# A change to a kernel

A Trainium2 kernel in raw Bass. Each change is traced through the code before it is run; then its result is given, and at the end why.

## The inputs

From the reference program:

~~~python
D_MODEL = 1024
BATCH = 1
SEQ = 1024
DEPTH = 1
CTX_LEN = 256
GRID_W = 64
GDN_HEADS = 4
GDN_DK = 128
GDN_DV = 128
GDN_CONV = 5
GDN_CHUNK = 64
DIFF_HEADS = 4
DIFF_DK = 64
DIFF_DV = 2 * DIFF_DK
Q_BLOCK = 128
ROPE_THETA = 10000.0
D_MIX = GDN_HEADS * GDN_DV + DIFF_HEADS * DIFF_DV
GDN_QK = GDN_HEADS * GDN_DK
GDN_QKV = 2 * GDN_QK + GDN_HEADS * GDN_DV
GDN_Z = GDN_HEADS * GDN_DV
GDN_GATES = 2 * GDN_HEADS
GDN_COLS = GDN_QKV + GDN_Z + 2 * GDN_GATES
DIFF_QK = DIFF_HEADS * 2 * DIFF_DK
DIFF_COLS = 2 * DIFF_QK + DIFF_HEADS * DIFF_DV
IN_COLS = GDN_COLS + DIFF_COLS
MOE_GROUPS = 4
EXPERTS_PER_GROUP = 8
N_EXPERTS = MOE_GROUPS * EXPERTS_PER_GROUP
TOPK_IN_GROUP = 2
D_EXPERT = 512
EXPERT_BLOCK = 128
LN_EPS = 1e-5
NORM_EPS = 1e-6
kernel_name = 'hybrid_gdn_diffattn_hmoe_block'
~~~

The reference program's inputs, by name, type and shape:

~~~text
x: float32 [1, 1024, 1024]
c: float32 [1, 1024]
ctx: float32 [1, 256, 1024]
c_ctx: float32 [1024]
w_ada: float32 [1, 1024, 6144]
b_ada: float32 [1, 6144]
w_in: float32 [1, 1024, 3600]
conv_w: float32 [1, 5, 1536]
gdn_a_log: float32 [1, 2, 4]
gdn_dt_bias: float32 [1, 2, 4]
gdn_norm_w: float32 [1, 128]
diff_lambda: float32 [1, 4, 64]
diff_norm_w: float32 [1, 128]
w_out: float32 [1, 1024, 1024]
ln1_g: float32 [1, 1024]
ln1_b: float32 [1, 1024]
w_router_group: float32 [1, 1024, 4]
b_router_group: float32 [1, 4]
w_router_expert: float32 [1, 1024, 32]
b_router_expert: float32 [1, 32]
w_expert_gate: float32 [1, 32, 1024, 512]
w_expert_up: float32 [1, 32, 1024, 512]
w_expert_down: float32 [1, 32, 512, 1024]
ln2_g: float32 [1, 1024]
ln2_b: float32 [1, 1024]
~~~

## The kernel

This version passes the check below. Parts that the changes do not touch are left out, as marked.

~~~python
import math
from contextlib import ExitStack, contextmanager
import numpy as np
import concourse.bass as bass
from concourse import mybir
F32 = mybir.dt.float32
I32 = mybir.dt.int32
F32R = mybir.dt.float32r
ALU = mybir.AluOpType
ACT = mybir.ActivationFunctionType
AX = mybir.AxisListType.X
P = 128
D = 1024
KD = D // P
SEQ, CTX = 1024, 256
TL, TC = SEQ // P, CTX // P
TT = TL + TC
TOK = SEQ + CTX
# ... lines 19 to 21 left out
NC = 512
CONV = 5
NMOD = 6 * D
NG, NE, EG = 4, 32, 8
DE = 512
SUB = 32
SUBS = P // SUB
QUADS = 2 * SEQ // P + NE // SUBS
BLOCKS = QUADS * SUBS
RANKS = BLOCKS + 4
PLAN_EXPERT, PLAN_QUADS, PLAN_EXPERTS, PLAN_BLOCKS = 0, NE, NE + 1, NE + 2
PLAN = PLAN_BLOCKS + 1
# ... lines 34 to 39 stand in the diff
LN_EPS, NORM_EPS = 1e-5, 1e-6
LAM_INIT = 0.8 - 0.6 * math.exp(0.0)
GDN_GATES_AT = 4 * HD
DIFF_AT = GDN_GATES_AT + 16
TAIL_AT = [DIFF_AT + HD, DIFF_AT, DIFF_AT + 2 * HD, 3 * HD]
BIG = 1.0e30
GATE_KINDS = 5
G_DECAY, G_NEGC, G_EGC, G_ETOT, G_TAIL = range(GATE_KINDS)
LEVELS32 = 5
class Link:
    def __init__(self, eng, sem):
        self.eng, self.sem, self.base, self.n = eng, sem, 0, 0
# ... lines 52 to 66 left out
class Machine:
    def __init__(self, nc, dram):
        self.nc, self.dram = nc, dram
        self.top, self.limit = 16512, 229312
        self.high = 229312 - 4 * (H * TOK + TT * HD + TT * 16)
        self.psum = nc.alloc_psum_tensor("psum", [P, 8 * NC], F32)
        self.keep = {}
    def sb(self, name, shape, dt=F32):
        size = 4 * int(np.prod(shape[1:]))
        t = self.nc.alloc_sbuf_tensor_at(name, shape, dt, offset=self.top)
        self.top += -(-size // 32) * 32
        assert self.top <= self.limit, f"{name} ends at {self.top}"
        return t
    def bank(self, b, n=NC, at=0):
        return self.psum[:, b * NC + at:b * NC + at + n]
    def sem(self, name, lasting=False):
        s = self.nc.alloc_semaphore(name)
        if not lasting:
            self.phase_sems.append(s)
        return s
    def scratch(self, name, shape, dt=F32):
        self.dram[name] = self.nc.dram_tensor(name, shape, dt, kind="Internal").ap()
        return self.dram[name]
def split_product(nc, out, x, w, first, final):
    for n, (a, b) in enumerate(((x[0], w[0]), (x[1], w[0]), (x[0], w[1]))):
        last = nc.tensor.matmul(out, a, b, start=(first and n == 0), stop=(final and n == 2))
    return last
def one(ap, i):
    return ap[bass.ds(i, 1)]
# ... lines 96 to 99 left out
def layer_norm_stats(nc, dve, link, st, mv, src, plain=False):
    for c in range(2):
        last = nc.vector.bn_stats(st[:, c, :], src[:, c * NC:(c + 1) * NC])
    link(last, plain=plain)
# ... lines 104 to 107 left out
class Modulation:
    def __init__(self, m, g, bank, ring, part):
        self.m, self.g, self.bank, self.ring, self.part = m, g, bank, ring, part
        self.loaded = [m.sem(f"ada_loaded{g}_{u}") for u in range(len(ring))]
        self.product, self.kept, self.turned, self.cols_kept = (
            m.sem(f"ada_{n}{g}") for n in ("product", "kept", "turned", "cols_kept"))
        self.w = m.dram["w_ada"].rearrange("(k p) (g n) -> g k p n", p=P, n=GW)
    def load(self, sp, k):
        u, n = k % len(self.ring), k // len(self.ring)
        if n:
            sp.wait_ge(self.product, k - len(self.ring) + 1)
        sp.dma_start(self.ring[u][:, :], self.w[self.g, k]).then_inc(self.loaded[u], 16)
    def multiply(self, pe, k):
        m, u, n = self.m, k % len(self.ring), k // len(self.ring)
        pe.wait_ge(self.loaded[u], 16 * n + 16)
# ... lines 123 to 130 left out
    def turn(self, pe, chunks, banks):
        m = self.m
        pe.wait_ge(self.kept, 1)
        for j in range(4):
            for c in chunks:
                at = 32 * c
                last = m.nc.tensor.matmul(m.bank(banks[c], 2, 2 * j), self.part[at:at + 32, j * P:(j + 1) * P],
                                          m.keep["ident"][at:at + 32, at:at + 2], start=True, stop=True, tile_position=(at, 0))
        last.then_inc(self.turned, 1)
    def keep_columns(self, dve, chunks, banks, first):
        m, modT = self.m, self.m.keep["modT"]
        dve.wait_ge(self.turned, 1)
        for n, c in enumerate(chunks):
            j = first + 4 * n
            last = m.nc.vector.tensor_copy(modT[:, j:j + 4, :], m.bank(banks[c], 8).rearrange("p (j r) -> p j r", r=2))
        last.then_inc(self.cols_kept, 1)
    def scale_columns(self, dve, scale):
        dve.wait_ge(self.cols_kept, 1)
        here = self.m.keep["modT"][:, scale * KD:(scale + 1) * KD, :]
        return self.m.nc.vector.tensor_scalar(here, here, 1.0, None, ALU.add)
def normed_input(m):
    nc, d = m.nc, m.dram
    mask = m.sb("mask", [P, 7, P])
    m.spare = {"masks": (m.top - 4 * 6 * P, m.top)}
    modT = m.sb("modT", [P, 5 * KD, 2])
# ... lines 156 to 158 left out
    m.keep.update(mask=mask, modT=modT, ident=mask[:, 0, :], ones=mask[:, 1, :], tri=[mask[:, 2, :], mask[:, 3, :]],
                  before=mask[:, 4, :], neg=[mask[:, 5, :], mask[:, 6, :]])
    m.keep.update(small=small, eps_ln=small[:, 68:69], eps_norm=small[:, 69:70])
    ident = m.keep["ident"]
    m.scratch("mod_rows", [6, D])
# ... lines 164 to 186 left out
    loaded = [m.sem(f"x_loaded{u}") for u in range(TT)]
# ... lines 188 to 199 left out
    with nc.Block() as block:
        @block.sync
        def _(sp):
            def load(t):
                sp.dma_start(xt[t][:, :], x[t]).then_inc(loaded[t], 16)
            load(0)
            sp.dma_start(craw[:, :, :], d["c_cols"].rearrange("p (k r) -> p k r", r=2)).then_inc(c_loaded, 16)
            sp.dma_start(small[:, :], d["small"]).then_inc(small_loaded, 16)
            load(1)
            sp.dma_start(mask[:, :, :], d["masks"].rearrange("p (s n) -> p s n", n=P)).then_inc(small_loaded, 16)
            for t in range(2, 7):
                load(t)
            for k in range(KD):
                if k < 3:
                    load(7 + k)
                ada.load(sp, k)
# ... lines 216 to 223 left out
        def _(act):
            def deviation(t):
                act.wait_ge(stats, t + 1)
                nc.scalar.activation(sd[t][:, :], mv[t][:, 1:2], ACT.Sqrt, bias=m.keep["eps_ln"]).then_inc(std, 1)
            def norm(t):
                act.wait_ge(shifted, t + 1)
                nc.scalar.activation(xt[t][:, :], xt[t][:, :], ACT.Identity, scale=sd[t][:, :], bias=nb[t][:, :]).then_inc(normed, 1)
# ... lines 231 to 233 left out
            def modulate(k, dst):
                for r, here in STREAMS:
                    last = nc.scalar.activation(dst[:, here], hT[:, k, here], ACT.Identity,
                                                scale=modT[:, KD + k, r:r + 1], bias=modT[:, k, r:r + 1])
# ... lines 238 to 256 left out
        def _(pe):
            def turn(t):
# ... lines 259 to 262 left out
                for k in range(KD):
                    last = nc.tensor.transpose(turned_x(t, k < LOW_K)[:, k % LOW_K, :], xt[t][:, k * P:(k + 1) * P], ident)
# ... lines 265 to 285 left out
        def _(dve):
            link = Link(dve, own)
            def measure(t):
                dve.wait_ge(loaded[t], 16)
# ... lines 290 to 298 left out
            def modulate(k):
                if k >= 2:
                    dve.wait_ge(rested, k - 1)
                for r, here in STREAMS:
                    last = nc.vector.tensor_scalar(h[k % 2][:, here], hT[:, k, here],
                                                   modT[:, KD + k, r:r + 1], modT[:, k, r:r + 1], ALU.mult, ALU.add)
# ... lines 305 to 323 left out
            for k in range(KD):
                if k in BY_ACT:
                    dve.wait_ge(by_act, BY_ACT.index(k) + 1)
                    src = made[k]
                else:
                    modulate(k)
                    src = h[k % 2]
                dve.wait_ge(headed, k + 1)
                nc.vector.tensor_tensor(hT_rest[:, k, :], src[:, :], hT_head[:, k, :], ALU.subtract).then_inc(rested, 1)
# ... lines 333 to 341 left out
def load_head(m, sp, c):
    if c == 0:
        sp.dma_start(m.keep["cw"][:, :], m.dram["conv_cols"]).then_inc(m.keep["cw_loaded"], 16)
    sp.dma_start(m.keep["wm"][c % 2][:, :, :], m.dram["w_in"][:, c * P:(c + 1) * P].rearrange("(k p) n -> p k n", p=P)
                 ).then_inc(m.keep["wm_loaded"][c % 2], 16)
def load_tail(m, sp, g):
    at, loaded = TAIL_AT[g], m.keep["wt_loaded"][g % 2]
    sp.dma_start(m.keep["wt"][g % 2][:, :, 0:NC], m.dram["w_in"][:, at:at + NC].rearrange("(k p) n -> p k n", p=P)).then_inc(loaded, 16)
    if TAIL_AT[g] == DIFF_AT + 2 * HD:
        gates = m.dram["w_in"][:, GDN_GATES_AT:DIFF_AT].rearrange("(k p) n -> p k n", p=P)
        sp.dma_start(m.keep["wt"][g % 2][:, :, NC:], gates).then_inc(loaded, 16)
# ... lines 353 to 355 left out
def delta_inputs(m):
    nc, d, ident, hT_head, hT_rest = (m.nc, m.dram, m.keep["ident"], m.keep["hT_head"], m.keep["hT_rest"])
# ... lines 358 to 378 left out
    raw = [m.sb(f"raw{u}", [P, TT, P]) for u in range(2)]
# ... lines 380 to 392 left out
    QK = 2 * H
# ... lines 394 to 399 left out
    with nc.Block() as block:
# ... lines 401 to 409 left out
        def _(pool):
# ... lines 411 to 414 left out
            for c in range(PARTS):
                u, h = c % 2, c % H
                if c >= H:
                    pool.wait_ge(normed if c < QK else kept, c + 1)
                    src = nrm[u] if c < QK else raw[u]
                    dst = d["k" if c < QK else "v"][:, :, h * P:(h + 1) * P].rearrange("t p n -> p t n")
                    pool.dma_start(dst, src[:, :, :]).then_inc(tok_stored[u], 16)
# ... lines 422 to 428 left out
        def _(pe):
# ... lines 430 to 439 left out
            def turn(c):
                pe.wait_ge(silued, c + 1)
                pe.wait_ge(kept, c)
                for t in range(tiles(c)):
                    at = t * P + (gap if t >= TL else 0)
                    last = nc.tensor.transpose(m.psum[:, 3 * NC + t * P:3 * NC + (t + 1) * P],
                                               act_out[c % 2][:, at:at + P], ident)
                last.then_inc(turned, 1)
            def turn_back(c):
                pe.wait_ge(normed, c + 1)
                for g, t0 in enumerate(range(0, tiles(c), 4)):
# ... lines 451 to 453 left out
                    for t in range(t0, min(t0 + 4, tiles(c))):
                        last = nc.tensor.transpose(m.bank(6 + n % 2, P, (t - t0) * P), nrm[c % 2][:, t, :], ident)
# ... lines 456 to 477 left out
        def _(act):
            for c in range(PARTS + 1):
# ... lines 480 to 485 left out
                if c < PARTS:
# ... lines 487 to 490 left out
                    if c >= H or c < 2:
                        src = m.psum[:, SEQ:TOK] if c >= H else hT_head[:, 0, SEQ:TOK]
                        nc.scalar.activation(padded[u][:, 2 * gap + SEQ:2 * gap + TOK], src, ACT.Copy)
# ... lines 494 to 509 left out
                if c:
# ... lines 511 to 517 left out
                    nc.scalar.activation(raw[u][:, 0:n, :], m.psum[:, 3 * NC:3 * NC + n * P].rearrange("p (t n) -> p t n", n=P),
                                         ACT.Copy).then_inc(kept, 1)
                    if b < QK:
                        act.wait_ge(summed, b + 1)
                        nc.scalar.activation(sd[:, :], ssq[:, :], ACT.Sqrt, bias=m.keep["eps_norm"]).then_inc(rooted, 1)
        @block.vector
        def _(dve):
# ... lines 525 to 534 left out
            for c in range(PARTS):
# ... lines 536 to 555 left out
                if 1 <= c <= QK:
# ... lines 557 to 563 left out
                    link(nc.vector.tensor_tensor(nrm[u][:, 0:n, :], raw[u][:, 0:n, :], raw[u][:, 0:n, :], ALU.mult))
# ... lines 565 to 573 left out
                    nc.vector.tensor_tensor(nrm[u][:, 0:n, :], raw[u][:, 0:n, :], sd[:, 0:n].unsqueeze(2).to_broadcast([P, n, P]),
                                            ALU.mult).then_inc(normed, 1)
    m.top = top
def token_inputs(m):
    nc, d, ident = m.nc, m.dram, m.keep["ident"]
# ... lines 579 to 602 left out
    g_loaded, g_own, folded, softened, gated, sums, rows_kept, rows_stored_, tailed, exped, exped_e, decayed = (
        m.sem("dg_" + n) for n in ("loaded", "own", "folded", "softened", "gated", "sums", "rows_kept", "rows_stored", "tailed", "exped",
                                   "exped_e", "decayed"))
    K, Q, V, Z = range(4)
    PREPARE = 3
    items = [(g, t) for g in range(4) for t in (FIRST_TILES if g == K else range(TT if g == V else TL))]
    ends = [sum(g <= e for g, _ in items) for e in range(4)]
    turning = ends[Q]
    small_loaded = m.sem("d_small_loaded")
    read, roped, turned, turned_kept = (m.sem("d_" + n) for n in ("read", "roped", "turned", "turned_kept"))
    proj, headed, split = (m.keep["d_" + n] for n in ("proj", "headed", "split"))
    kept, stored = m.sem("d_kept"), m.sem("d_stored")
    at = m.high + 4 * H * TOK
    wa = [nc.alloc_sbuf_tensor_at(f"wa_late{u}", [P, GW], F32, offset=at + 4 * GW * u) for u in range(2)]
    parts = [nc.alloc_sbuf_tensor_at("ada_part_late0", [P, PIECE], F32, offset=at + 4 * 2 * GW),
# ... lines 618 to 623 stand in the diff
    own = m.sem("d_dve_link")
    stores = [(Q, t) for t in range(TL)] + [(Z, t) for t in range(TL)]
    def gate(k, r):
        return gates[:, :, :].rearrange("p t (k r h) -> p t k r h", k=2, r=2)[:, :, k, r, :]
    def span(g):
        return NC + 16 * (g == V)
    def right_bank(n):
        return m.bank((4, 7)[n % 2], NC + 16 - LEFT)
    def in_turn(before, item, after):
        for n, (g, t) in enumerate(items):
            if n == PREPARE + (ends[g - 1] if g else 0) and g + 1 < 4:
                before(g + 1)
            item(n, g, t)
            if 0 <= n - 2 < turning:
                after(n - 2, *items[n - 2])
    with nc.Block() as block:
        @block.sync
        def _(sp):
            sp.dma_start(rope[:, :, :, :], d["rope"].rearrange("(t p) (f n) -> p t f n", p=P, f=2)).then_inc(small_loaded, 16)
            sp.dma_start(rg[:, :, :, :], d["rep_gates"].rearrange("p (w r h) -> p w r h", w=2, r=2)).then_inc(g_loaded, 16)
            def store(n):
                g, t = stores[n]
                if g == Q:
                    sp.wait_ge(turned_kept, ends[K] + t + 1)
# ... lines 648 to 662 stand in the diff
                store(n)
            sp.wait_ge(proj, ends[Q])
            load_tail(m, sp, Z)
            sp.wait_ge(roped, turning)
# ... lines 667 to 673 stand in the diff
                    ahead.load_k(sp, r, s)
            sp.dma_start(ahead.compact[:, :, :], d["compact"].rearrange("p (s n) -> p s n", n=P // 4)).then_inc(ahead.compact_loaded, 16)
            for n in range(TL, 2 * TL):
                store(n)
                if n == TL + 4:
                    sp.wait_ge(rows_kept, 1)
                    sp.dma_start(d["gc_rows"].rearrange("r q n -> q r n"), rows[:, :, :]).then_inc(rows_stored_, 16)
                elif n == TL + 5:
                    sp.wait_ge(rows_stored_, 16)
                    for s in range(2):
                        for r in range(2):
                            ahead.load_row(sp, r, s)
# ... lines 686 to 691 stand in the diff
                for k in range(KD):
                    if part is ada[1] and k < 2:
                        pool.wait_ge(ada[0].product, KD - 1 + k)
                    part.load(pool, k)
            for r in range(2):
                ahead.mask_row(pool, r, 0)
        @block.tensor
        def _(pe):
            def product_in_two(n, x, w, first, final):
                for i, (a, b) in enumerate(((x[0], w[0]), (x[1], w[0]), (x[0], w[1]))):
                    for out, part in ((m.bank(n % 3, LEFT), b[:, 0:LEFT]), (right_bank(n), b[:, LEFT:])):
# ... lines 703 to 741 left out
            def turn(n, g, t):
# ... lines 743 to 745 left out
                for h in range(H):
                    last = nc.tensor.transpose(m.bank(5 + n % 2, P, h * P), rc[:, h * P:(h + 1) * P], ident)
# ... lines 748 to 752 left out
        def _(act):
# ... lines 754 to 765 left out
            def item(n, g, t):
# ... lines 767 to 771 left out
                if g == V and t == 8:
                    act.wait_ge(ada[0].turned, 1)
                    act.wait_ge(rows_stored[0], 32)
                if g == V and t == 9:
                    act.wait_ge(ada[1].turned, 1)
                    act.wait_ge(rows_stored[1], 32)
# ... lines 778 to 789 left out
            def soften():
# ... lines 791 to 795 left out
                nc.scalar.activation(ge[:, :, :, :, :], ge[:, :, :, :, :], ACT.Ln, bias=1.0).then_inc(softened, 1)
# ... lines 797 to 804 left out
            def keep_turned(n, g, t):
                act.wait_ge(turned, n + 1)
                src = m.bank(5 + n % 2)
                if g == K:
                    dst, src = dkT[:, :, t * P:(t + 1) * P], src.rearrange("p (h n) -> p h n", h=H)
                else:
                    free_stage()
                    dst = stage[:, :]
                nc.scalar.activation(dst, src, ACT.Copy).then_inc(turned_kept, 1)
# ... lines 814 to 818 left out
        def _(dve):
# ... lines 820 to 862 left out
            def step_gates():
# ... lines 864 to 867 left out
                for k, dst in ((0, gx[:, B]), (1, gx[:, A])):
                    cp(dst[:, 0, TC:TT, :], gate(k, 0)[:, 0:TL, :])
                    cp(dst[:, 0, 0:TC, :], gate(k, 0)[:, TL:TT, :])
                    for s in range(TT):
                        last = cp(dst[:, 1, s, :], gate(k, 1)[:, TT - 1 - s, :])
# ... lines 873 to 908 left out
class DeltaAhead:
# ... lines 910 to 925 left out
    def load_row(self, sp, r, s):
        row = self.m.dram["gc_rows"][r, s * H:(s + 1) * H, :].rearrange("h n -> (h n)").unsqueeze(0).to_broadcast([P, HD])
        sp.dma_start(self.rowb[r][s % 2][:, :, :].rearrange("p h n -> p (h n)"), row).then_inc(self.row_loaded[r][s % 2], 16)
    def load_k(self, sp, r, s):
        here = slice(self.tile(r, s) * P, (self.tile(r, s) + 1) * P)
        sp.dma_start(self.kT[r][s % 3][:, :, :], self.m.dram["kT"][:, :, here].rearrange("h p n -> p h n")
# ... lines 932 to 936 left out
    def decay(self, act, r, s):
        self.pool_row.wait(act, "RM", r, s)
        for h in range(H):
            last = self.m.nc.scalar.activation(self.dec[r][:, h, :], self.rowb[r][s % 2][:, h, :], ACT.Exp,
                                               bias=self.m.keep["G"][:, r, s, G_DECAY, h:h + 1])
        self.act_front.done(last, "dec", r, s)
def delta_rule(m):
    nc, d = m.nc, m.dram
# ... lines 945 to 1022 left out
    with nc.Block() as block:
        @block.sync
        def _(sp):
# ... lines 1026 to 1029 left out
            def load_kq(r, s):
# ... lines 1031 to 1034 left out
                for src, dst in ((d["kT"], kT), (d["qT"], qT))[:1 + with_out(s)]:
                    sp.dma_start(dst[r][s % 3][:, :, :], src[:, :, here].rearrange("h p n -> p h n")).then_inc(kq_loaded[r][s % 3], 16)
            def load_v(r, s):
                ago(dve_scan, sp, "R", r, s, 2)
                src = d["v"][tile(r, s)].rearrange("p (h n) -> p h n", h=H)
                sp.dma_start(vt[r][s % 2][:, :, :], src).then_inc(v_loaded[r][s % 2], 16)
            def load_k(r, s):
                ago(pe_scan, sp, "KV", r, s, 2)
                src = d["k"][tile(r, s)].rearrange("p (h n) -> p h n", h=H)
                sp.dma_start(kt[r][s % 2][:, :, :], src).then_inc(k_loaded[r][s % 2], 16)
# ... lines 1045 to 1241 left out
        def _(act):
            def copy(dst, src, scale=1.0):
                return nc.scalar.activation(dst, src, ACT.Copy, scale=scale)
# ... lines 1245 to 1302 left out
        def _(dve):
# ... lines 1304 to 1310 left out
            def turned(dst, src):
                return nc.vector.transpose(dst[:, :, :].rearrange("p h n -> p (h n)"), src[:, :, :].rearrange("p h n -> p (h n)"))
# ... lines 1313 to 1435 left out
class HeadOutputs:
    def __init__(self, m):
# ... lines 1438 to 1445 left out
        self.loaded = [m.sem(f"g_loaded{u}", lasting=True) for u in range(2)]
# ... lines 1447 to 1450 left out
    def load(self, sp, t):
        d, u = self.m.dram, t % 2
        if t >= 2:
            sp.wait_ge(self.kept, t - 1)
        for dst, src in ((self.of[u][:, :], d["o"][0, t + TC]), (self.orv[u][:, :], d["o"][1, TT - 1 - t]), (self.z[u][:, :], d["z"][t]),
                         (self.Y[u][:, H:, :].rearrange("p h n -> p (h n)"), d["od"][t])):
            sp.dma_start(dst, src).then_inc(self.loaded[u], 16)
    def first_heads(self, t):
        return self.Y[t % 2][:, 0:H, :].rearrange("p h n -> p (h n)")
    def join(self, dve, t):
        u = t % 2
        dve.wait_ge(self.loaded[u], 64 * (t // 2) + 64)
# ... lines 1463 to 1470 left out
    def root(self, act, t):
        ms = self.ms[t % 2][:, :]
        act.wait_ge(self.summed, t + 1)
        self.m.nc.scalar.activation(ms, ms, ACT.Sqrt, bias=self.m.keep["eps_norm"], scale=1.0 / P).then_inc(self.rooted, 1)
# ... lines 1475 to 1484 left out
    def turn(self, pe, t):
# ... lines 1486 to 1490 left out
        for k in range(KD):
            last = m.nc.tensor.transpose(m.psum[:, k * P:(k + 1) * P], self.Y[t % 2][:, k, :], m.keep["ident"])
        last.then_inc(self.turned, 1)
    def keep(self, act, t):
        act.wait_ge(self.turned, t + 1)
        for g in range(2):
            last = self.m.nc.scalar.activation(self.yT[t % 2][:, g * H:(g + 1) * H, :].rearrange("p k n -> p (k n)"), self.m.bank(g),
                                               ACT.Copy, scale=self.m.keep["nw"][:, g:g + 1])
# ... lines 1499 to 1506 left out
def attention(m):
    nc, d, ident = m.nc, m.dram, m.keep["ident"]
# ... lines 1509 to 1514 left out
    m.after = m.top
# ... lines 1516 to 1524 left out
    SC = float(DK) ** -0.5
# ... lines 1526 to 1556 left out
    with nc.Block() as block:
        @block.sync
        def _(sp):
            sp.dma_start(lamr[:, :, :], d["rep_lambda"].rearrange("p (a n) -> p a n", n=DK)).then_inc(lam_loaded, 16)
            def load(t):
                sp.wait_ge(scored[0], H * (t - 1))
                sp.wait_ge(scored[1], H * (t - 1))
                sp.dma_start(qT[t % 2][:, :, :], d["dqT"][t].rearrange("p (h n) -> p h n", h=H)).then_inc(q_loaded[t % 2], 16)
# ... lines 1565 to 1569 left out
            for dst, src in ((nw[:, :], d["norm_cols"]),
                             (rep_mod[:, :], d["mod_rows"][2:3, :].to_broadcast([P, D])),
                             (w_out[:, :, :], d["w_out"].rearrange("(k p) n -> p k n", p=P))):
                sp.dma_start(dst, src).then_inc(w_loaded, 16)
            for t in range(TL):
                if t + 2 < TL:
                    load(t + 2)
                store(t)
                if 2 <= t < 4:
                    sp.wait_ge(stored[t - 2], 16)
                    outputs.load(sp, t - 2)
# ... lines 1581 to 1589 left out
        def _(pe):
# ... lines 1591 to 1606 left out
            def turn(n, g):
# ... lines 1608 to 1613 left out
                for t in range(t0, t0 + w):
                    last = nc.tensor.transpose(m.bank(6, P, (t - t0) * P), A[n % 2][:, t * P:(t + 1) * P], ident)
# ... lines 1616 to 1646 left out
        def _(act):
            def exp(n, c, a, z, part, done):
                act.wait_ge(maxed[c], n + 1)
                nc.scalar.activation(E[n % 2][c][:, a:z], scores(c, a, z), ACT.Exp, bias=mx[n % 2][c][:, 2:3],
                                     scale=SC, accum_out=rs[n % 2][c][:, part:part + 1]).then_inc(done, 1)
# ... lines 1652 to 1749 left out
def mixed_output(m):
    nc, d, ident, modT = m.nc, m.dram, m.keep["ident"], m.keep["modT"]
    raw = m.keep["raw"] = {"hidden": nc.alloc_sbuf_tensor_at("raw_hidden", [P, SLOTS, 2, KD, DE], F32, offset=COLD)}
# ... lines 1753 to 1779 left out
    with nc.Block() as block:
        @block.sync
        def _(sp):
# ... lines 1783 to 1797 left out
            for t in range(TL):
                if t + 2 < TL:
                    outputs.load(sp, t + 2)
# ... lines 1801 to 1812 left out
        def _(act):
            def deviation(w, t):
                act.wait_ge(stats[w], t + 1)
                nc.scalar.activation(sd[w][t % 2][:, :], mv[w][t % 2][:, 1:2], ACT.Sqrt, bias=m.keep["eps_ln"]).then_inc(std[w], 1)
            def keep_x(t):
# ... lines 1818 to 1820 left out
                for k in range(KD if t < TL - 1 else KD // 2):
                    if t == TL - 2 and k == 3:
                        deviation(0, TL - 1)
                    last = nc.scalar.activation(h2T[t % 2][:, k, :], m.bank(4 + k // 4)[:, k % 4 * P:(k % 4 + 1) * P], ACT.Identity,
                                                scale=modT[:, 4 * KD + k, 0:1], bias=modT[:, 3 * KD + k, 0:1])
                last.then_inc(x_kept, 1)
            def norm_again(t):
# ... lines 1828 to 1832 left out
                nc.scalar.activation(xn[u][:, :], x1[u][:, :], ACT.Identity, scale=sd[1][u][:, :], bias=nb[u][:, :]).then_inc(x_normed, 1)
# ... lines 1834 to 1836 left out
            def gate(t):
# ... lines 1838 to 1840 left out
            gate(2)
            outputs.keep(act, 1)
            for t in range(TL):
# ... lines 1844 to 1850 left out
                gate(t + 3)
# ... lines 1852 to 1856 left out
        def _(dve):
# ... lines 1858 to 1914 left out
            for k in range(KD // 2, KD):
                last = nc.vector.tensor_scalar(h2T[(TL - 1) % 2][:, k, :], m.bank(4 + k // 4)[:, k % 4 * P:(k % 4 + 1) * P],
                                               modT[:, 4 * KD + k, 0:1], modT[:, 3 * KD + k, 0:1], ALU.mult, ALU.add)
            last.then_inc(x_half_kept, 1)
        @block.tensor
        def _(pe):
# ... lines 1921 to 1932 left out
            def turn_x(t):
# ... lines 1934 to 1936 left out
                for k in range(KD):
                    last = nc.tensor.transpose(m.psum[:, 4 * NC + k * P:4 * NC + (k + 1) * P], xn[t % 2][:, k * P:(k + 1) * P], ident)
# ... lines 1939 to 1958 left out
                    turn_x(t - 1)
            route(TL - 2)
            turn_x(TL - 1)
            route(TL - 1)
    m.top, m.limit = m.after, HOT
def slot_of(place):
    return (place + 1) % SLOTS
def expert_loader(m, sp, place, u, copied=None):
    plan, raw, loaded = m.keep["plan"], m.keep["raw"], m.keep["raw_loaded"]
    e = sp.value_load(plan[0:1, bass.ds(place + PLAN_EXPERT, 1)], min_val=0, max_val=NE - 1)
    h = slot_of(u)
# ... lines 1970 to 1980 stand in the diff
        load("down", raw["down"][:, u % 2, :, :], loaded["down"][u % 2])
    return hidden, down
KE = DE // P
LONG = 8
def routing(m, block):
    nc, d, small = m.nc, m.dram, m.keep["small"]
    choice = m.keep["choice"]
    gate = m.keep["gate"] = m.sb("gate", [P, 2, TL])
    row = m.keep["row"] = m.sb("row", [P, 2, TL], I32)
    m.after_rows = m.top
    plan = m.keep["plan"] = m.sb("plan", [P, PLAN], I32)
    ranks = m.keep["ranks"] = m.sb("ranks", [P, RANKS], I32)
    tok = m.keep["tok"] = m.sb("tok", [P, QUADS + 2], I32)
# ... lines 1994 to 1999 stand in the diff
    routed = m.keep["routed"] = m.sem("r_routed")
    raw["down"] = m.sb("raw_down", [P, 2, DE // P, D])
    m.keep["now"] = {"hidden": m.sb("now_hidden", [P, 2, KD, DE]), "down": m.sb("now_down", [P, DE // P, D])}
    top = m.top
    ids, eg = m.keep["ids"], choice.eg
    N = NE
    sums_of = m.sb("r_sums_of", [P, 2, P], F32R)
    v = {n: m.sb("r_" + n, [P, TL]) for n in "gsum e2 den".split()}
    total, x, nblk, some, key, pos, ends, base = (m.sb("r_" + n, [P, NE]) for n in "total x nblk some key pos ends base".split())
    own_col = m.sb("r_own_col", [P, NE])
    key_col, pos_col, nblk_col, used, last_, planf = (m.sb("r_" + n, [P, 1]) for n in "key_col pos_col nblk_col used last planf".split())
# ... lines 2011 to 2021 left out
    part_of, in_part = m.sb("r_part_of", [P, PICKS]), m.sb("r_in_part", [P, PICKS])
    part_hot, row_hot = m.sb("r_part_hot", [P, PICKS, QUADS], F32R), m.sb("r_row_hot", [P, PICKS, P], F32R)
    is_part = m.sb("r_is_part", [P, PICKS, QUADS])
    dve_did, act_did, rounded, counted, chosen, keyed, sorted_, placed_, based = (
        m.sem("r_" + n) for n in "dve act rounded counted chosen keyed sorted placed based".split())
    ordered, order_turned, planned, listed, turned, picked, token_summed, token_ready = (
        m.sem("r_" + n) for n in "ordered order_turned planned listed turned picked token_summed token_ready".split())
    lowered = m.sem("r_lowered")
    EXACT = 12582912.0
    @block.sync
    def _(sp):
# ... lines 2033 to 2038 stand in the diff
                part()
    @block.gpsimd
    def _(pool):
        pool.wait_ge(token_ready, 1)
        for u in range(2):
            pool.indirect_dma_start(out=xg[u][:, :], out_offset=None, in_=d["xn2"],
                                    in_offset=bass.IndirectOffsetOnAxis(ap=tok[:, u:u + 1], axis=0)).then_inc(gathered[u], 16)
    @block.vector
    def _(dve):
        link = Link(dve, dve_did)
        tt, ts, red = nc.vector.tensor_tensor, nc.vector.tensor_scalar, nc.vector.tensor_reduce
        stt, cp = nc.vector.scalar_tensor_tensor, nc.vector.tensor_copy
        number = small[:, COUNT:COUNT + NE]
        identity = m.keep["ident"][:, 0:NE]
        def nearest(dst, src, scale, shift):
            link(ts(x_of(dst), src, scale, shift, ALU.mult, ALU.add))
            link(ts(x_of(dst), x_of(dst), EXACT, None, ALU.add))
            link(ts(dst, x_of(dst), -EXACT, None, ALU.add))
        def x_of(dst):
            return x[:, 0:dst.shape[-1]]
        def column(dst, values):
            link(tt(own_col[:, :], values, identity, ALU.mult))
            link(red(dst, own_col[:, :], AX, ALU.add))
# ... lines 2062 to 2128 left out
        link(ts(planf[:, :], planf[:, :], 1.0 / SUBS, None, ALU.mult))
# ... lines 2130 to 2139 left out
        link(nc.vector.reciprocal(gate[:, 0, :], v["den"][:, :]))
        link(tt(gate[:, 1, :], gate[:, 0, :], v["e2"][:, :], ALU.mult))
# ... lines 2142 to 2153 left out
    def _(pe):
        ones, before = sums_of[:, 0, :], sums_of[:, 1, :]
# ... lines 2156 to 2165 left out
        nc.tensor.matmul(m.psum[0:1, 6 * NC:6 * NC + P], lists[:, 0:1], m.keep["ident"], start=True, stop=True).then_inc(order_turned, 1)
# ... lines 2167 to 2172 left out
        nc.tensor.matmul(m.psum[0:1, 5 * NC:5 * NC + P], lists[:, 1:2], m.keep["ident"], start=True, stop=True).then_inc(turned, 1)
# ... lines 2174 to 2178 left out
def experts(m, block):
    nc, d, ident, modT, plan, ranks, tok = (m.nc, m.dram, *(m.keep[n] for n in ("ident", "modT", "plan", "ranks", "tok")))
    raw, loads = m.keep["raw"], m.keep["raw_loaded"]
# ... lines 2182 to 2184 left out
    rep_ln = m.keep["late_ln"] = nc.alloc_sbuf_tensor_at("j_rep_ln", [P, 2, D], F32, offset=COLD + 4 * D * TL)
    early = m.keep["early"] = m.sem("j_early", lasting=True)
    WIDE = D // SUBS
    U2 = range(2)
    now = m.keep["now"]
    xg, gathered = m.keep["xg"], m.keep["gathered"]
    yo = [m.sb(f"i_y{u}", [P, SUBS, WIDE]) for u in U2]
    assert m.top <= COLD
    m.top, m.limit = m.spare["masks"]
    hs = m.sb("i_silu", [P, P])
    hh = [m.sb(f"i_h{u}", [P, P]) for u in U2]
    hT = [m.sb(f"i_hT{u}", [P, P]) for u in U2]
# ... lines 2197 to 2203 stand in the diff
    all_stored = m.sem("i_all_stored")
    nothing_ready, nothing_stored = m.sem("i_nothing_ready"), m.sem("i_nothing_stored")
    stored = [m.sem(f"i_stored{u}") for u in U2]
    x_turned = [m.sem(f"i_x_turned{u}") for u in U2]
    x_kept = [m.sem(f"i_x_kept{u}") for u in U2]
    silued, mixed, h_turned, y_kept = (m.sem("i_" + n) for n in ("silued", "mixed", "h_turned", "y_kept"))
    ybt = d["yb"].rearrange("(q s p) (j n) -> q j p s n", s=SUBS, p=SUB, j=SUBS)
    ybq = d["yb"].rearrange("(q p) n -> q p n", p=P)
    LOW = 2 * SEQ // P
    X_PARTS = ((0, 3), (3, 6), (6, 8), (8, 8))
    def blocks(eng, start=None, block=None, end=None):
        nb = eng.value_load(plan[0:1, PLAN_BLOCKS:], min_val=LOW * SUBS, max_val=BLOCKS)
# ... lines 2216 to 2218 left out
        with ExitStack() as deeper:
            for q in range(QUADS):
                if q >= LOW:
                    deeper.enter_context(eng.If(nb > q * SUBS))
                run(start, q, q // 2, q % 2)
                with ExitStack() as inner:
                    for s in range(SUBS if block else 0):
                        if q >= LOW and s:
                            inner.enter_context(eng.If(nb > q * SUBS + s))
                        block(q, q // 2, q % 2, s)
                run(end, q, q // 2, q % 2)
        return nb
    def place_of(eng, b):
        return eng.value_load(ranks[0:1, b:b + 1], min_val=0, max_val=NE - 1)
    def third(value):
        return (value * 43) >> 7
    def wait_down_loaded(eng, place):
        eng.wait_ge(loads["down"][0], ((place >> 1) + 1) * 16)
        eng.wait_ge(loads["down"][1], (((place + 1) >> 1) + 1) * 16)
    def down_slot(place, k):
# ... lines 2239 to 2244 stand in the diff
        return ap.rearrange("p w (b j x) -> p j w b x", j=SUBS, x=SUB)[:, j]
    def hidden_bank(s):
        return m.bank(2 + s % 2, 2 * P)
    def down_bank(s):
        return m.bank(5 + s % 2, WIDE)
    @block.sync
    def _(sp):
        sp.wait_ge(routed, 1)
        experts_ = sp.value_load(plan[0:1, PLAN_EXPERTS:PLAN_EXPERTS + 1], min_val=2, max_val=NE)
        nq = sp.value_load(plan[0:1, PLAN_QUADS:PLAN_QUADS + 1], min_val=LOW, max_val=QUADS)
        def follow(place, u):
# ... lines 2256 to 2264 left out
        sp.wait_ge(copied["hidden"], experts_ * KD)
# ... lines 2266 to 2269 left out
        with sp.Fori(0, QUADS - LOW) as j:
            with sp.If(nq < j + LOW + 1):
                sp.dma_start(flat(one(ybq, j + LOW)).rearrange("p (k n) -> p k n", k=KD), nothing[:, :].unsqueeze(1).to_broadcast([P, KD, D // KD])).then_inc(nothing_stored, 16)
# ... lines 2273 to 2277 left out
    def _(pool):
        def gather(q, i, u):
            pool.wait_ge(x_turned[u], i)
            pool.indirect_dma_start(out=xg[u][:, :], out_offset=None, in_=d["xn2"],
                                    in_offset=bass.IndirectOffsetOnAxis(ap=tok[:, q:q + 1], axis=0)).then_inc(gathered[u], 16)
        pool.wait_ge(routed, 1)
        nc.gpsimd.memset(nothing[:, :], 0.0).then_inc(nothing_ready, 1)
        blocks(pool, start=lambda q, i, u: gather(q + 2, i + 1, u))
    @block.tensor
    def _(pe):
        def turn_x(i, u):
# ... lines 2289 to 2295 stand in the diff
            for k in ks:
                for j in range(SUBS):
                    last = nc.tensor.matmul(by_blocks(hidden_bank(s)[j * SUB:(j + 1) * SUB, :]), xm[u][:, k, s * SUB:(s + 1) * SUB],
                                            columns_of(now["hidden"][:, :, k, :], j), start=(k == 0), stop=(k == KD - 1),
                                            tile_position=(0, j * SUB))
                last.then_inc(used["hidden"], 1)
        def down(b, s, place):
            pe.wait_ge(h_turned, b + 1)
            if b >= 1:
                pe.wait_ge(y_kept, b - 1)
            pe.wait_ge(copied["down"], place * KE + KE)
            for k in range(KE):
                for j in range(SUBS):
# ... lines 2309 to 2312 left out
        def body(q, i, u, s):
            b = q * SUBS + s
            here, after = place_of(pe, b), place_of(pe, b + 1)
            v, r = (u, s + 1) if s + 1 < SUBS else (1 - u, 0)
# ... lines 2317 to 2319 left out
            hidden(b + 1, v, r, after, range(KD // 2))
            hidden(b + 1, v, r, after, range(KD // 2, KD))
# ... lines 2322 to 2324 left out
        first = place_of(pe, 0)
        for k in range(KD):
            if k < KD - 1:
                pe.wait_ge(first_kept, k + 1)
            else:
                pe.wait_ge(x_kept[0], 1)
            hidden(0, 0, 0, first, range(k, k + 1))
        blocks(pe, lambda q, i, u: turn_x(i + u, 1 - u), body)
    @block.scalar
    def _(act):
        def shape(i, u, ks):
            if ks[0] == 0:
# ... lines 2337 to 2343 stand in the diff
                last.then_inc(x_kept[u], 1)
        def gate(b, s):
            act.wait_ge(used["hidden"], b * KD + KD)
            act.wait_ge(mixed, b)
            nc.scalar.activation(hs[:, :], hidden_bank(s)[:, 0:P], ACT.Silu).then_inc(silued, 1)
        def copy_down(place, b):
            wait_down_loaded(act, place)
            for k in range(KE):
                act.wait_ge(used["down"], b * KE + k + 1)
                nc.scalar.activation(now["down"][:, k, :], down_slot(place, k), ACT.Copy).then_inc(copied["down"], 1)
        def body(q, i, u, s):
            b = q * SUBS + s
            here, after = place_of(act, b), place_of(act, b + 1)
            if X_PARTS[s][0] < X_PARTS[s][1]:
                shape(i + u, 1 - u, X_PARTS[s])
            gate(b + 1, (s + 1) % SUBS)
            with act.If(here < after):
                copy_down(here + 1, b)
            if q >= LOW or s == SUBS - 1:
                act.wait_ge(y_kept, b + 1)
        def store(q, i, u):
            for j in range(SUBS):
# ... lines 2366 to 2371 stand in the diff
            nc.scalar.activation(now["down"][:, k, :], raw["down"][:, 0, k, :], ACT.Copy).then_inc(copied["down"], 1)
        gate(0, 0)
        nq = (blocks(act, block=body, end=store) + (SUBS - 1)) >> 2
        act.wait_ge(stored[0], ((nq + 1) >> 1) * (16 * SUBS))
        act.wait_ge(stored[1], (nq >> 1) * (16 * SUBS))
        act.sem_inc(all_stored, 1)
    @block.vector
    def _(dve):
        def copy_hidden(at, counts, b):
            for first in range(SLOTS):
                dve.wait_ge(loads["hidden"][slot_of(first)], counts[first])
            loaded = raw["hidden"][:, bass.ds(at, 1), :, :, :].rearrange("p a w k n -> p (a w) k n")
            for k in range(KD):
                dve.wait_ge(used["hidden"], b * KD + k + 1)
                nc.vector.tensor_copy(now["hidden"][:, :, k, :], loaded[:, :, k, :]).then_inc(copied["hidden"], 1)
# ... lines 2387 to 2390 left out
        def keep_y(b, i, u, s):
            dve.wait_ge(used["down"], b * KE + KE)
            if s == 0:
                dve.wait_ge(stored[u], 16 * SUBS * i)
            nc.vector.tensor_tensor(yo[u][:, s, :], down_bank(s), rep_g[:, :], ALU.mult).then_inc(y_kept, 1)
# ... lines 2396 to 2398 left out
            dve.wait_ge(mixed, b + 1)
            if b >= 2:
                dve.wait_ge(used["down"], (b - 1) * KE)
            nc.vector.transpose(hT[s % 2][:, :], hh[s % 2][:, :]).then_inc(h_turned, 1)
        def body(q, i, u, s):
            b = q * SUBS + s
            if q > LOW and s == 0:
                ahead[:] = [place_of(dve, b + 1), look(b + 2)]
            after, (later, at, counts) = ahead
            with dve.If(after < later):
                copy_hidden(at, counts, b + 1)
            ahead[:] = [later, look(b + 3)]
# ... lines 2411 to 2417 stand in the diff
        for k in range(KD):
            nc.vector.tensor_copy(now["hidden"][:, :, k, :], raw["hidden"][:, slot_of(0), :, k, :]).then_inc(copied["hidden"], 1)
        here, (after, at, counts) = place_of(dve, 0), look(1)
        with dve.If(here < after):
            copy_hidden(at, counts, 0)
        ahead = [after, look(2)]
        mix(0, 0)
        blocks(dve, block=body)
    m.top = top
def combine(m):
    nc, d, gate, row, ident = m.nc, m.dram, m.keep["gate"], m.keep["row"], m.keep["ident"]
    x1, rep_ln, early = m.keep["x1"], m.keep["late_ln"], m.keep["early"]
# ... lines 2430 to 2445 left out
    with nc.Block() as block:
# ... lines 2447 to 2487 left out
        def _(dve):
            link = Link(dve, own)
            tt, stt = nc.vector.tensor_tensor, nc.vector.scalar_tensor_tensor
            nc.vector.tensor_scalar(by_alpha[:, :], ident, ALPHA, None, ALU.mult)
            tt(by_gate[:, :, :, :].rearrange("p j t n -> p (j t) n"), ident.unsqueeze(1).to_broadcast([P, 2 * TL, P]),
               gate[:, :, :].rearrange("p j t -> p (j t)").unsqueeze(2).to_broadcast([P, 2 * TL, P]), ALU.mult).then_inc(diagonal, 1)
# ... lines 2494 to 2516 left out
        def _(act):
            def deviation(t):
                act.wait_ge(stats, t + 1)
                nc.scalar.activation(sd[t][:, :], mv[t][:, 1:2], ACT.Sqrt, bias=m.keep["eps_ln"]).then_inc(std, 1)
            def scale(t):
                act.wait_ge(inverted, t + 1)
                act.wait_ge(centred, t + 1)
                nc.scalar.activation(acc[t][:, :], acc[t][:, :], ACT.Identity, scale=sd[t][:, :]).then_inc(scaled, 1)
            for t in range(TL):
                deviation(t)
                if t in BY_POOL:
                    scale(t)
def program(nc, dram):
    m = Machine(nc, dram)
# ... lines 2531 to 2568 left out
def kernel(x, c, ctx, c_ctx, w_ada, b_ada, w_in, conv_w, gdn_a_log, gdn_dt_bias, gdn_norm_w,
# ... lines 2570 to 2594 left out
    dram = {}
    for name, a in arrays.items():
        a = arrays[name] = np.ascontiguousarray(a)
        dram[name] = nc.dram_tensor("in_" + name, a.shape, mybir.dt.from_np(a.dtype), kind="ExternalInput").ap()
    dram["out"] = nc.dram_tensor("out", (SEQ, D), F32, kind="ExternalOutput").ap()
    program(nc, dram)
    r = run(nc, [{"in_" + k: a for k, a in arrays.items()}], core_ids=[0])
    return r.results[0]["out"].reshape(1, SEQ, D)
~~~

## The check

Each version is built for the chip and then run in the instruction-level simulator with its race detector on. The run must end, and the outputs must be finite and agree with the reference within bounds. A version can fail by a data race, a semaphore race, a deadlock, NaN or inf, wrong values, a read of memory that it has not written, or a refusal by the build. The simulator fills memory that was never written with NaN and refuses most reads of bytes that still belong to an earlier tile.

## Change 1, to the kernel above

~~~diff
--- before.py
+++ after.py
@@ -34,6 +34,7 @@
 COUNT = 96
 SMALL = COUNT + P
 SLOTS = 3
+RUN = 2
 HOT = 229312 - 4 * 4 * KD * DE
 COLD = HOT - 4 * 2 * KD * DE
 ALPHA = 2.0 ** 0.25
@@ -618,6 +619,7 @@
              nc.alloc_sbuf_tensor_at("ada_part_late1", [P, PIECE], F32, offset=at + 4 * (2 * GW + PIECE))]
     ada = [Modulation(m, g + 1, 3, wa, parts[g]) for g in range(2)]
     bias_loaded = [m.sem(f"ada_bias_loaded{g}") for g in range(2)]
+    expert_rows_stored = m.sem("ada_expert_rows_stored")
     rows_stored, scaled = [m.sem(f"ada_rows_stored{g}") for g in range(2)], m.sem("ada_scaled")
     ADA_ITEMS = [[3, 3, 4, 5, 5, 6, 7, 8], [*range(10, 18)]]
     SHIFTS, SCALES = {2: 7, 3: 4}, {0: 5, 1: 6}
@@ -648,15 +650,16 @@
                 else:
                     sp.wait_ge(kept, TT + t + 1)
                 sp.dma_start(d["dqT" if g == Q else "z"][t], stage[:, :]).then_inc(stored, 16)
-            def store_rows(g, chunks, to):
+            def store_rows(g, chunks, to, done):
                 sp.wait_ge(ada[g].kept, 1)
                 for n, c in enumerate(chunks):
                     sp.dma_start(d["mod_rows"][to:to + 1, n * PIECE:(n + 1) * PIECE], parts[g][32 * c:32 * c + 1, :]
-                                 ).then_inc(rows_stored[g], 16)
+                                 ).then_inc(done, 16)
             def load_bias(g):
                 sp.dma_start(parts[g][:, :], d["b_rows"][:, (g + 1) * PIECE:(g + 2) * PIECE]).then_inc(bias_loaded[g], 16)
             load_bias(0)
-            store_rows(0, (0, 1), 2)
+            store_rows(0, (0, 1), 2, rows_stored[0])
+            store_rows(0, (2, 3), 3, expert_rows_stored)
             sp.wait_ge(proj, ends[K])
             load_tail(m, sp, V)
             for n in range(TL - 2):
@@ -667,7 +670,8 @@
             load_bias(1)
             for n in range(TL - 2, TL):
                 store(n)
-            store_rows(1, (2, 3), 5)
+            store_rows(1, (0, 1), 4, expert_rows_stored)
+            store_rows(1, (2, 3), 5, rows_stored[1])
             sp.wait_ge(proj, ends[V])
             for s in range(2):
                 for r in range(2):
@@ -686,6 +690,7 @@
             for g in range(2):
                 sp.wait_ge(rows_stored[g], 32)
             sp.wait_ge(stored, 16 * 2 * TL)
+            sp.wait_ge(expert_rows_stored, 64)
         @block.gpsimd
         def _(pool):
             for part in ada:
@@ -1970,11 +1975,14 @@
     def load(n, dst, done):
         src = m.dram[f"w_{n}"].rearrange("e (k p) n -> e p k n", p=P)
         sp.dma_start(dst, one(src, e).rearrange("e p k n -> (e p) k n")).then_inc(done, 16)
+    def load_runs(n, dst, done):
+        src = m.dram[f"w_{n}"].rearrange("e (a p r) n -> e p a (r n)", p=P, r=RUN)
+        sp.dma_start(dst.rearrange("p (a r) n -> p a (r n)", r=RUN), one(src, e).rearrange("e p a n -> (e p) a n")).then_inc(done, 16)
     def hidden():
         if copied and place is not SLOTS - 1:
             sp.wait_ge(copied["hidden"], (place - (SLOTS - 1)) * KD)
-        load("gate", raw["hidden"][:, h, 0, :, :], loaded["hidden"][h])
-        load("up", raw["hidden"][:, h, 1, :, :], loaded["hidden"][h])
+        load_runs("gate", raw["hidden"][:, h, 0, :, :], loaded["hidden"][h])
+        load_runs("up", raw["hidden"][:, h, 1, :, :], loaded["hidden"][h])
     def down():
         if copied:
             sp.wait_ge(copied["down"], (place - 1) * KE)
@@ -1994,6 +2002,7 @@
     raw = m.keep["raw"]
     m.keep["raw_loaded"] = {n: [m.sem(f"w_{n}_loaded{u}", lasting=True) for u in range(k)] for n, k in (("hidden", SLOTS), ("down", 2))}
     rep_g = m.keep["rep_g"] = m.sb("rep_g", [P, D // SUBS])
+    run_mod = m.keep["run_mod"] = m.sb("run_mod", [P, 2, KD])
     xg = m.keep["xg"] = [m.sb(f"i_x{u}", [P, D]) for u in range(2)]
     gathered = m.keep["gathered"] = [m.sem(f"i_gathered{u}", lasting=True) for u in range(2)]
     gate_loaded = m.keep["gate_loaded"] = m.sem("r_gate_loaded")
@@ -2033,6 +2042,9 @@
         for j in range(SUBS):
             here = d["mod_rows"][5:6, j * (D // SUBS):(j + 1) * (D // SUBS)]
             sp.dma_start(rep_g[j * SUB:(j + 1) * SUB, :], here.to_broadcast([SUB, D // SUBS])).then_inc(gate_loaded, 16)
+        for w in range(2):
+            sp.dma_start(run_mod[:, w, :].rearrange("p (a r) -> p a r", r=RUN),
+                         d["mod_rows"][3 + w].rearrange("(a p r) -> p a r", p=P, r=RUN)).then_inc(gate_loaded, 16)
         sp.wait_ge(planned, 1)
         for place in range(2):
             for part in expert_loader(m, sp, place, place):
@@ -2197,7 +2209,7 @@
     nothing = m.sb("i_nothing", [P, D // KD])
     m.top, m.limit = m.spare["choice"]
     xm = [m.sb(f"i_xm{u}", [P, KD, P]) for u in U2]
-    rep_g = m.keep["rep_g"]
+    rep_g, run_mod, mod_ready = m.keep["rep_g"], m.keep["run_mod"], m.sem("i_mod_ready")
     routed, gate_loaded, first_kept = m.keep["routed"], m.keep["gate_loaded"], m.sem("i_first_kept")
     copied = {n: m.sem(f"i_{n}_copied") for n in now}
     used = {n: m.sem(f"i_{n}_used") for n in now}
@@ -2239,6 +2251,8 @@
         return raw["down"][:, bass.ds(place & 1, 1), k, :].rearrange("p a n -> p (a n)")
     def hidden_slot(place):
         return nc.s_assert_within(place + 1 - third(place + 1) * SLOTS, 0, SLOTS - 1)
+    def run_columns(x, k):
+        return x[:, :].rearrange("t (a p r) -> t a r p", p=P, r=RUN)[:, k // RUN, k % RUN, :]
     def by_blocks(ap):
         return ap.rearrange("p (w b x) -> p w b x", w=2, x=SUB)
     def columns_of(ap, j):
@@ -2289,7 +2303,7 @@
             pe.wait_ge(gathered[u], 16 * i + 16)
             pe.wait_ge(x_kept[1 - u], i + u)
             for k in range(KD):
-                last = nc.tensor.transpose(m.bank(k // 4)[:, k % 4 * P:(k % 4 + 1) * P], xg[u][:, k * P:(k + 1) * P], ident)
+                last = nc.tensor.transpose(m.bank(k // 4)[:, k % 4 * P:(k % 4 + 1) * P], run_columns(xg[u], k), ident)
             last.then_inc(x_turned[u], 1)
         def hidden(b, u, s, place, ks):
             pe.wait_ge(copied["hidden"], place * KD + ks[-1] + 1)
@@ -2337,7 +2351,7 @@
                 act.wait_ge(x_turned[u], i + 1)
             for k in range(*ks):
                 last = nc.scalar.activation(xm[u][:, k, :], m.bank(k // 4)[:, k % 4 * P:(k % 4 + 1) * P], ACT.Identity,
-                                            scale=modT[:, 4 * KD + k, 0:1], bias=modT[:, 3 * KD + k, 0:1])
+                                            scale=run_mod[:, 1, k:k + 1], bias=run_mod[:, 0, k:k + 1])
                 if i == 0 and u == 0 and k < KD - 1:
                     last.then_inc(first_kept, 1)
             if ks[1] == KD:
@@ -2366,6 +2380,7 @@
                 act.dma_start(ybt[q, j], yo[u][j * SUB:(j + 1) * SUB, :, :]).then_inc(stored[u], 16)
         act.wait_ge(routed, 1)
         act.sem_inc(loads["down"][1], 16)
+        act.wait_ge(mod_ready, 1)
         shape(0, 0, (0, KD))
         act.wait_ge(loads["down"][0], 16)
         for k in range(KE):
@@ -2411,7 +2426,8 @@
             mix(b + 1, (s + 1) % SUBS)
             keep_y(b, i, u, s)
         dve.wait_ge(routed, 1)
-        dve.wait_ge(gate_loaded, 16 * SUBS)
+        dve.wait_ge(gate_loaded, 16 * (SUBS + 2))
+        nc.vector.tensor_scalar(run_mod[:, 1, :], run_mod[:, 1, :], 1.0, None, ALU.add).then_inc(mod_ready, 1)
         for first in range(1, SLOTS):
             dve.sem_inc(loads["hidden"][slot_of(first)], 32)
         dve.wait_ge(loads["hidden"][slot_of(0)], 32)
~~~

### Trace

1. The hunks, in order.
- `RUN = 2`, a constant.
- `expert_rows_stored`, a new semaphore in `token_inputs`.
- `store_rows` takes `done`. Group 0 stores chunks (0,1) to row 2 on `rows_stored[0]` and now chunks (2,3) to row 3 on `expert_rows_stored`. Group 1 stores chunks (0,1) to row 4 on `expert_rows_stored` and (2,3) to row 5 on `rows_stored[1]`.
- The sync stream's last wait of the block: `expert_rows_stored` at 64.
- `load_runs` reads gate and up weights with rows grouped `(a p r)`.
- `run_mod` [P, 2, KD] in SBUF, loaded by two DMAs on `gate_loaded`.
- `mod_ready` and `run_columns`. The transposes of `xg` read stepped columns. The activation into `xm` takes scale and bias from `run_mod`.
- ACT waits `mod_ready`. DVE waits `16 * (SUBS + 2)`, then adds 1 to `run_mod[:, 1, :]`.

2. Does the permutation agree on both sides of the product? Weight slot k = 2a + r, partition p holds row 256a + 2p + r. `run_columns(x, k)` gives column 256(k//2) + 2p + k%2. For k = 0 these are 0, 2, ..., 254; for k = 3 they are 257, 259, ..., 511; for k = 7 they are 769, ..., 1023. The weight rows for k = 7 are 768 + 2p + 1, the same list. `run_mod[p, w, 2a + r]` is `mod_rows[3 + w]` at 256a + 2p + r, again the same. The contraction over 1024 rows is complete.

3. Do rows 3 and 4 hold shift and scale? Each `Modulation` spans four pieces and two pieces fill one row of D, so PIECE is 512 and GW is 2048. `ada[0]` is group 1, columns 2048 to 4095, which are rows 2 and 3. `ada[1]` is group 2, rows 4 and 5. The existing stores to 2 and 5 match chunks (0,1) and (2,3). Old code used `modT[:, 3 * KD + k, 0:1]` as bias and `4 * KD + k` as scale. Row 3 is therefore the shift and row 4 the scale. Partition 32c of a part is the r = 0 stream, the same one. The router's `h2T` still uses `modT`, unchanged. The scale gets its 1.0 from the new `tensor_scalar`, once. Values agree.

4. Are the `run_mod` loads awaited? `gate_loaded` receives 4 × 16 from `rep_g` and 2 × 16 from `run_mod`, total 96, and DVE waits 16 × 6 = 96. DVE then writes `run_mod` and increments `mod_ready`, which ACT awaits before `shape(0, 0, ...)`. The bias half is also covered, since DVE saw all 96 first. The only printed later readers are on ACT, after that wait.

5. Could that wait deadlock? SP issues the six DMAs before `wait_ge(planned, 1)`. DVE needs only `routed` and those loads, and its increment comes before its waits on weights. ACT has already done its `sem_inc(loads["down"][1], 16)`. No cycle appears.

6. Are the operands legal? The transpose input is [P, 128] fp32 with an element step of 2, its partitions still in dim 0, and its output is one contiguous 128-column slice of PSUM. The DMA to `run_mod` has 128 partitions outermost on both sides and a contiguous pair last. The weight load keeps partitions first at the destination and merges r and n, which are contiguous in both. `run_mod` takes 64 bytes per partition; the exact top of that arena depends on omitted lines, so no total can be formed.

7. Who reads `mod_rows` 3 and 4, and when? The four new stores add 4 × 16 = 64, and SP waits 64 before the block ends. The reads come in a later block. That side is closed.

8. The sources of those stores are `parts[0]` and `parts[1]`. When are their bytes reused? `at = m.high + 4 * H * TOK`, and `m.high` reserves H*TOK floats, then TT*HD floats, then TT*16. So `at` is the start of the TT*HD area, ten tiles of HD = 512 floats, 2048 bytes each. `wa` takes 2 × 8192 = 16384 bytes, tiles 0 to 7. `parts[0]` starts at 16384, exactly tile 8. `parts[1]` starts at 18432, exactly tile 9. Both are 2048 bytes.

9. The guards match that geometry: for V at t == 8 ACT does `act.wait_ge(ada[0].turned, 1)` and `act.wait_ge(rows_stored[0], 32)`; at t == 9 the same with `ada[1].turned` and `rows_stored[1]`. The write itself is in an omitted part of `item`, but the offsets and the paired guards place it right after them.

10. Do those guards cover the new reads? For g = 0, `rows_stored[0]` reaches 32 from the stores of partitions 0 and 32. The stores of partitions 64 and 96 come after them on the SP queue and increment only `expert_rows_stored`. ACT's tile 8 write covers those partitions. `ada[0].turned` orders TensorE's read, not these stores. For g = 1, partitions 0 and 32 go on `expert_rows_stored`, and `rows_stored[1]` counts only partitions 64 and 96.

11. Does something else order them? The only printed wait on `expert_rows_stored` is SP's last one, after the block's other work, and it releases nothing to ACT before V tile 8. SP's waits on `proj`, `roped` and `turned_kept` do not observe these DMAs. ACT's `free_stage` concerns `stored`, raised by other DMAs of the queue, later than the group 0 row stores. The Trainium skill's DMA page says completion is not FIFO per issuing engine and that the ordering an author has is the DMA's own completion semaphore. It does say a later descriptor's completion on one engine's queue implies the earlier one's read is done; that could make the overwrite harmless in time, but the passing code still carries `rows_stored` guards despite those same later `stored` DMAs, so that inference is not a printed ordering.

12. `load_bias(1)` writes `parts[1]` before its new reads, and `store_rows(1, ...)` waits `ada[1].kept`. That place is sound.

13. Weighing: layout, values, counts and progress all close. The reads of `parts[0]` partitions 64 and 96 against ACT's V tile 8 write, and of `parts[1]` partitions 0 and 32 against tile 9, have no wait between them. The forecast is a reported data race, met first at V tile 8. The remaining doubt is whether the detector counts same-queue order for DMA reads.

Verdict before the run: it fails with a data race (chance of passing: 12 in 100).

### Result

The version passed the check. It also gave the right result on a Trainium2 chip.

## Why change 1 passed

A near version failed with a semaphore race:

~~~text
SemaphoreRace: Activation (I-3845) waits for semaphore $158 ada_rows_stored0 >= 32, which can be met by SP (I-2353) (incremented it to 16), SP (I-2354) (incremented it to 32) and also by SP (I-2356) (incremented it to 48), SP (I-2357) (incremented it to 64): on hardware the wait may pass after either.
~~~

From that version to this one:

~~~diff
--- before.py
+++ after.py
@@ -620,4 +620,5 @@
     ada = [Modulation(m, g + 1, 3, wa, parts[g]) for g in range(2)]
     bias_loaded = [m.sem(f"ada_bias_loaded{g}") for g in range(2)]
+    expert_rows_stored = m.sem("ada_expert_rows_stored")
     rows_stored, scaled = [m.sem(f"ada_rows_stored{g}") for g in range(2)], m.sem("ada_scaled")
     ADA_ITEMS = [[3, 3, 4, 5, 5, 6, 7, 8], [*range(10, 18)]]
@@ -650,14 +651,14 @@
                     sp.wait_ge(kept, TT + t + 1)
                 sp.dma_start(d["dqT" if g == Q else "z"][t], stage[:, :]).then_inc(stored, 16)
-            def store_rows(g, chunks, to):
+            def store_rows(g, chunks, to, done):
                 sp.wait_ge(ada[g].kept, 1)
                 for n, c in enumerate(chunks):
                     sp.dma_start(d["mod_rows"][to:to + 1, n * PIECE:(n + 1) * PIECE], parts[g][32 * c:32 * c + 1, :]
-                                 ).then_inc(rows_stored[g], 16)
+                                 ).then_inc(done, 16)
             def load_bias(g):
                 sp.dma_start(parts[g][:, :], d["b_rows"][:, (g + 1) * PIECE:(g + 2) * PIECE]).then_inc(bias_loaded[g], 16)
             load_bias(0)
-            store_rows(0, (0, 1), 2)
-            store_rows(0, (2, 3), 3)
+            store_rows(0, (0, 1), 2, rows_stored[0])
+            store_rows(0, (2, 3), 3, expert_rows_stored)
             sp.wait_ge(proj, ends[K])
             load_tail(m, sp, V)
@@ -670,6 +671,6 @@
             for n in range(TL - 2, TL):
                 store(n)
-            store_rows(1, (0, 1), 4)
-            store_rows(1, (2, 3), 5)
+            store_rows(1, (0, 1), 4, expert_rows_stored)
+            store_rows(1, (2, 3), 5, rows_stored[1])
             sp.wait_ge(proj, ends[V])
             for s in range(2):
@@ -688,6 +689,7 @@
                             ahead.load_row(sp, r, s)
             for g in range(2):
-                sp.wait_ge(rows_stored[g], 64)
+                sp.wait_ge(rows_stored[g], 32)
             sp.wait_ge(stored, 16 * 2 * TL)
+            sp.wait_ge(expert_rows_stored, 64)
         @block.gpsimd
         def _(pool):
~~~

The fragile place is the reuse of `parts[0]` and `parts[1]` under V tiles 8 and 9. In the near version all four group 0 row stores raised `rows_stored[0]`. SP I-2353 and I-2354 brought it to 32, I-2356 and I-2357 to 64, and ACT's `act.wait_ge(rows_stored[0], 32)` could be met by either pair. The message states that rule. Passing `done` leaves exactly two increments on that semaphore, and the last wait falls from 64 to 32 to match.

The remaining reads are likely covered by SP queue order. The DMA page says that when a later descriptor of one engine's queue completes, earlier ones have finished reading. An overwrite of the source needs no more. For group 1, `store_rows(1, (0, 1), 4, expert_rows_stored)` comes before the equally shaped `store_rows(1, (2, 3), 5, rows_stored[1])`, so ACT's wait for 32 covers both pairs. For group 0 the new pair comes after the awaited pair, but before `load_tail(m, sp, V)`, whose weights the V products need, and before the Q stores counted by `stored`. The TensorE and ACT waits that use those are not printed. `sp.wait_ge(expert_rows_stored, 64)` ensures that rows 3 and 4 have landed before the block ends.

The trace in hindsight. Step 11 went wrong. It stated the rule that likely decides, that a later completion on one engine's queue implies the earlier read is done, then dismissed it as "not a printed ordering". The guards' existence in the passing code was taken as proof that queue order does not count; that does not follow. For group 1, step 10 missed that the awaited pair is issued after the new one with the same shape. For group 0, step 11 set aside the later `stored` DMAs and never considered `load_tail(m, sp, V)`, issued right after the new stores. Step 13 then forecast a data race that the run did not report; for tile 9 its claim of no wait between the reads and the write is false, since the wait on `rows_stored[1]` covers the earlier reads. The page's warning that completion is not FIFO concerns landed writes and DMAs on different sets of engines; the hazard here was a source read. Both issue orders are printed. Step 8's byte layout, step 4's 96 and step 7's 64 recount correctly.

To carry over. When DMAs are added that read a buffer about to be overwritten, keep their increments off a semaphore with an exact wait unless that wait is raised to count them too or they are ordered after that wait or after the increments it counts, and check whether an awaited DMA issued later on the same queue and engines already proves their reads done. A later data descriptor's completion alone proves nothing about their writes.
